# A change to a kernel

A Trainium2 kernel in raw Bass. Each change is traced through the code before it is run; then its result is given, and at the end why.

## The inputs

From the reference program:

~~~python
D_MODEL = 1024
BATCH = 1
SEQ = 256
DEPTH = 1
SSM_HEADS = 16
SSM_HEAD_DIM = 64
SSM_WIDTH = SSM_HEADS * SSM_HEAD_DIM
SSM_GROUPS = 2
SSM_STATE = 128
CONV_WIDTH = 4
CHUNK = 128
CONV_DIM = SSM_WIDTH + 2 * SSM_GROUPS * SSM_STATE
ATT_HEADS = 16
ATT_HEAD_DIM = 64
ATT_WIDTH = ATT_HEADS * ATT_HEAD_DIM
Q_BLOCK = 128
MIX_WIDTH = SSM_WIDTH + ATT_WIDTH
D_FF = 4 * D_MODEL
SPLITS = [SSM_WIDTH,
          SSM_WIDTH + CONV_DIM,
          SSM_WIDTH + CONV_DIM + SSM_HEADS,
          SSM_WIDTH + CONV_DIM + SSM_HEADS + ATT_WIDTH,
          SSM_WIDTH + CONV_DIM + SSM_HEADS + 2 * ATT_WIDTH,
          SSM_WIDTH + CONV_DIM + SSM_HEADS + 3 * ATT_WIDTH]
IN_COLS = SPLITS[-1] + ATT_HEADS
DEEPNORM_ALPHA = (2.0 * DEPTH) ** 0.25
DEEPNORM_BETA = (8.0 * DEPTH) ** -0.25
LN_EPS = 1e-5
RMS_EPS = 1e-5
DEPTH_2 = 2
N_MIXERS = 4
N_MEM = 256
EPS = 1e-6
NEG = -1e30
D_FF_2 = ((8 * D_MODEL // 3 + 255) // 256) * 256
POOL_WINDOWS = (2, 4, 8, 16)
NSA_HEADS = 16
def setup_inputs(seed=0):
    out = dict(first_inputs(seed))
    for name, value in second_inputs(seed + 1).items():
        if name != "x":
            out[name + "_2"] = value
    return out
def setup_inputs(seed=0):
    import zlib
    import numpy as np
    out = dict(_drawn_inputs(seed))
    spreads = {}
    factors = {'b_ada': 3.237,
     'conv_b': 8.0,
     'ssm_norm_w': 3.103,
     'attn_norm_w': 3.121,
     'ln1_b': 5.349,
     'ln2_b': 5.633,
     'ffn1_norm_2': 5.324,
     'mix_norm_2': 3.997,
     'xattn_norm_2': 8.0,
     'mem_norm_2': 8.0,
     'ffn2_norm_2': 6.377,
     'pool_b_2': 3.204,
     'nsa_cmp_pos_2': 2.68,
     'final_norm_2': 2.804}
    for name, (base, spread) in spreads.items():
        noise = np.random.default_rng([zlib.crc32(name.encode()), seed]).standard_normal(out[name].shape)
        drawn = base * np.exp(spread * noise) if base else spread * noise
        out[name] = __import__('jax').numpy.asarray(drawn.astype(out[name].dtype))
    for name, factor in factors.items():
        out[name] = (out[name] * factor).astype(out[name].dtype)
    return out
~~~

## The kernel

This version passes the check below. Parts that the changes do not touch are left out, as marked.

~~~python
from contextlib import ExitStack
import concourse.bass as bass
from concourse import mybir
F32 = mybir.dt.float32
F32R = mybir.dt.float32r
ACT = mybir.ActivationFunctionType
ALU = mybir.AluOpType
AX = mybir.AxisListType
P = 128
S = 256
D = 1024
KC = D // P
# ... lines 13 to 22 left out
RING = 4
SLOT = 2048
AHEAD = 2
SHARE = 8
# ... lines 27 to 74 left out
        self.name, self.slots, self.size, self.n0, self.j0 = name, slots, size, n0, j0
# ... lines 76 to 83 left out
def build(nc, w, xT_d, memT_d, par_d, rows_d, cond_d, out_d):
    st = plan()
# ... lines 86 to 88 left out
    with ctx:
        def sb(name, shape, dt=F32, stack=ctx):
            return stack.enter_context(nc.sbuf_tensor(name, shape, dt))
# ... lines 92 to 95 left out
        w_lo = [sb(f"w_lo{b}", [P, SLOT], F32R) for b in range(RING)]
        w_hi = [sb(f"w_hi{b}", [P, SLOT], F32R) for b in range(RING)]
        X = sb("X", [P, KC, S])
        x_hi = sb("x_hi", [P, KC, S], F32R)
        x_lo = sb("x_lo", [P, KC, S], F32R)
        memN = sb("memN", [P, KC, S])
        par = sb("par", [P, NPAR])
        rows = sb("rows", [P, 64])
        ident = sb("ident", [P, P])
        U = sb("U", [P, P])
        SG = sb("SG", [P, S])
        mask = sb("mask", [P, S])
# ... lines 108 to 113 stand in the diff
        mod1 = sb("mod1", [P, 48])
        ln_mod = sb("ln_mod", [P, 2, KC])
        R = sb("R", [P, S])
        Rs = sb("Rs", [P, S])
        RT = sb("RT", [P, 2])
        RTs = sb("RTs", [P, 2])
        acc = sb("acc", [P, S])
        icnt = sb("icnt", [P, 4, 16])
# ... lines 122 to 140 left out
        def place(name, shape, dt, kib):
            with ExitStack() as a:
                if kib:
                    sb(f"pad_{name}", [P, int(kib * 256)], F32, a)
                return sb(name, shape, dt, a)
# ... lines 146 to 159 left out
        T8 = place("T8", [P, KC, S], F32, 64)
# ... lines 161 to 167 left out
        mod_w2 = [place(f"mod_x{k}", [P, SLOT], F32, kib) for k, kib in enumerate((8, 40))]
        mh = place("mh", [P, KC, S], F32R, 48)
        ml = place("ml", [P, KC, S], F32R, 56)
        V0 = place("V0", [P, 2, D], F32, 16)
        xc = place("xc", [P, 2, D], F32, 48)
        Y = place("Y", [P, 2, D], F32, 56)
        BT = place("BT", [P, 2, P], F32, 72)
        xce = place("xce", [P, D], F32, 68)
# ... lines 176 to 179 left out
        V = place("V", [P, 2, D], F32, 48)
# ... lines 181 to 186 left out
        bk = place("bk", [P, CMP_J, G_KV, NCMP], F32, 56)
        bk_hi = [place(f"bk_hi{b}", [P, CMP_J, 60], F32R, 60 + 8 * b) for b in range(2)]
        bk_lo = [place(f"bk_lo{b}", [P, CMP_J, 60], F32R, 64 + 8 * b) for b in range(2)]
        Xk = place("Xk", [P, KC, S], F32, 40)
        Xv = place("Xv", [P, 2, D], F32, 8)
        LC = place("LC", [P, 2, H * NCMP], F32, 52)
# ... lines 193 to 200 stand in the diff
        G = [pb(f"G{b}") for b in range(2)]
        L = [pb(f"L{b}") for b in range(2)]
# ... lines 203 to 208 stand in the diff
            if key not in sems:
                sems[key] = sem(key)
            return sems[key]
        def nth(name, count):
            return (SHARED[name][1] if name in SHARED else 0) + count
        s_load = [sem(f"s_load{b}") for b in range(RING)]
        s_hi = sem("s_hi")
        s_lo = sem("s_lo")
        s_mm = sem("s_mm")
# ... lines 218 to 224 left out
        def mod_buffer(k):
            if k < MOD_FIRST:
                return mod_w[k % 4], (k % 4, 16 * (k // 4 + 1))
            k -= MOD_FIRST
            return mod_w2[k % 2], (4 + k % 2, 16 * (k // 2 + 1))
        beside_slots = {"fox": [("wouta", 0), ("wouta", 1), ("wouta", 2)],
# ... lines 231 to 248 stand in the diff
            return par[:, COL[name] + k:COL[name] + k + 1]
        def bc(ap, shape):
            return ap.broadcast_to(shape)
        class Chain:
            def __init__(self, eng, name):
                self.eng, self.sem, self.n = eng, q(name), 0
            def __call__(self, ins):
                self.n += 1
                ins.then_inc(self.sem, 1)
                self.eng.wait_ge(self.sem, self.n)
        def taken(eng, j, i=0, groups=4):
            eng.wait_ge(s_ev[j % 2], j // 2 + 1 + i * (groups // 2))
        def all_taken(eng, j):
            for back in (1, 2):
                taken(eng, j - back)
        def tiles2(bank):
            return bank[:, :].rearrange("p (f c) -> p f c", f=2)
# ... lines 266 to 269 left out
        def _(sp):
            sp.dma_start(memN[:], memT_d).then_inc(q("mem_in"), 16)
            sp.dma_start(par[:], par_d).then_inc(s_par, 16)
            def load(s, slot, i=0):
                n = s.n0 + slot
                if n >= RING:
                    sp.wait_ge(s_mm, n - RING + 1 + i * RING)
                sp.dma_start(raw[n % RING][:, 0:s.size], w[s.name][slot + i * RING]).then_inc(s_load[n % RING], 16)
            for s in st.values():
                turns = s.slots // RING
# ... lines 280 to 282 left out
                if s.name == "xo0":
                    sp.wait_ge(s_mm, st["f1out0"].n0 + 16)
# ... lines 285 to 301 left out
            for ft in range(KC):
                sp.wait_ge(q("final"), ft + 1)
                sp.dma_start(out_d[:, ft, :], T8[:, ft, :]).then_inc(s_out, 16)
            sp.wait_ge(s_out, 16 * KC)
        @block.tensor
        def _(pe):
            mm = nc.tensor.matmul
            def mm3(out, l_hi, l_lo, r_hi, r_lo, start, stop):
                mm(out, l_hi, r_hi, start=start, stop=False)
                mm(out, l_hi, r_lo, start=False, stop=False)
                return mm(out, l_lo, r_hi, start=False, stop=stop)
# ... lines 313 to 316 left out
            def gemm_a(s, slot, j, x_h, x_l, kn=KC, nf=2, k0=0, start=True, stop=True, cols=S,
# ... lines 318 to 320 left out
                wh = w_hi[n % RING][:, 0:kn * nf * P].rearrange("p (k f c) -> p k f c", k=kn, f=nf)
                wl = w_lo[n % RING][:, 0:kn * nf * P].rearrange("p (k f c) -> p k f c", k=kn, f=nf)
# ... lines 323 to 329 left out
                last.then_inc(s_mm, 1)
            def gemm_b(s, slot, j, x_h, x_l, width=256, ready=None, k0=0):
                n = s.n0 + slot
                slot_begins(s, slot, j, 0, 4)
                wh = w_hi[n % RING][:, 0:KC * width].rearrange("p (k c) -> p k c", k=KC)
                wl = w_lo[n % RING][:, 0:KC * width].rearrange("p (k c) -> p k c", k=KC)
                for t in range(2):
                    for k in range(KC):
                        if ready and t == 0:
                            pe.wait_ge(q(ready), nth(ready, k + 1))
                        tk = slice(t * P, t * P + P)
                        last = mm3(G[j % 2][:, t * width:(t + 1) * width], x_h[:, k0 + k, tk], x_l[:, k0 + k, tk],
                                   wh[:, k, :], wl[:, k, :], k == 0, k == KC - 1)
                last.then_inc(s_mm, 1)
            def share(attention_name, at_, x_h, x_l, ready=None):
                turn, part = divmod(at_, SHARE)
# ... lines 346 to 352 left out
                wh = w_hi[n % RING][:, :].rearrange("p (k c) -> p k c", k=KC)
                wl = w_lo[n % RING][:, :].rearrange("p (k c) -> p k c", k=KC)
# ... lines 355 to 365 left out
                if part == SHARE - 1:
                    last.then_inc(s_mm, 1)
            def mean(name, bank, by_token=False):
                pe.wait_ge(q(name + ".acc"), nth(name + ".acc", KC))
                last = mm(bank[:, 0:S], ones_d[:], acc[:], start=True, stop=True)
                last.then_inc(q(name + ".mean"), 1)
                if by_token:
                    for t in range(2):
                        last = mm(T[0][:, t:t + 1], acc[:, t * P:(t + 1) * P], ones_d[:, 0:1], start=True, stop=True)
                    last.then_inc(q(name + ".mean"), 1)
# ... lines 376 to 392 left out
            def attention(name, heads, hd, keys, qk, pv, beside=None):
                units = [(h, t) for h in range(heads) for t in range(2)]
                per = 512 // hd
                for step in range(len(units) + 2):
                    if step < len(units):
# ... lines 398 to 400 left out
                        qk(h, t, L[step % 2]).then_inc(q(name + ".qk"), 1)
                    if 1 <= step <= len(units):
# ... lines 403 to 408 left out
                        for c in range((nk + P - 1) // P):
                            w_ = min(P, nk - c * P)
# ... lines 411 to 413 left out
                    if step >= 2:
# ... lines 415 to 422 left out
                        for c in range(nch):
                            w_ = min(P, nk - c * P)
# ... lines 425 to 430 left out
            pe.wait_ge(q("mem.acc"), 1)
            mm(L[1][:, 0:S], ones_d[:], T8[:, 0, :], start=True, stop=True).then_inc(q("mem.var"), 1)
# ... lines 433 to 452 left out
            mm(L[1][:, H:2 * H], U[:], a_t[:, 1, :], start=True, stop=True).then_inc(q("ssm.cs"), 1)
# ... lines 454 to 474 left out
            def from_states():
                for g in range(2):
                    pe.wait_ge(q("ssm.st"), g + 1)
                    mm(L[g][:, :], XB[:, 10 + g, P:2 * P], STt[:, g, :], start=True, stop=True).then_inc(q("ssm.off"), 1)
# ... lines 479 to 518 left out
            pe.wait_ge(q("fox.zero"), 1)
# ... lines 520 to 528 left out
            def ffn_in(s, ready, after_first=None):
# ... lines 530 to 534 left out
                turns = s.slots // RING - 1
# ... lines 536 to 540 left out
            def ffn_out(s, hidden, chunks, per_slot):
                kn = chunks // 2
                def tile_of(g, i=0, first=False):
                    for part in range(2):
                        if first:
                            pe.wait_ge(q(hidden), nth(hidden, (part + 1) * kn // per_slot))
# ... lines 547 to 556 left out
            mean8("ffout", L[1], "ffout.sq8")
            def ffn(l, f, before):
                ffn_in(st[f"f{f}in{l}"], before + ".lo", lambda: mean(before, L[0]))
                ffn_out(st[f"f{f}out{l}"], f"f{f}in{l}.lo", HID2, 1)
            def xattn(l, before):
                name = f"xa{l}"
                j = {x: st[f"x{x}{l}"].j0 for x in "qo"}
                for slot in range(4):
                    gemm_a(st[f"xq{l}"], slot, j["q"] + slot, x_hi, x_lo,
                           ready=before + ".lo" if slot == 0 else None)
                    if slot == 0:
                        mean(before, L[0])
                all_taken(pe, j["o"])
                if l == 0:
                    pe.wait_ge(s_back, 32)
                def qk(h, t, bank):
                    for c in range(2):
                        last = mm(bank[:, 0:S], qT[:, 2 * h + c, t * P:(t + 1) * P], Xk[:, 2 * h + c, :],
                                  start=c == 0, stop=c == 1)
                    return last
                attention(name, XH, 256, lambda t: S, qk, lambda h, c: Xv[:, c, h * 256:(h + 1) * 256])
                transposes(name + "t", AO)
                for slot in range(4):
                    gemm_a(st[f"xo{l}"], slot, j["o"] + slot, hid_hi, hid_lo,
                           ready=name + "t.lo" if slot == 0 else None)
# ... lines 582 to 598 stand in the diff
            for slot in range(4):
                gemm_a(st["nq"], slot, st["nq"].j0 + slot, x_hi, x_lo,
                       ready="f1out1.lo" if slot == 0 else None)
                if slot == 0:
                    mean("f1out1", L[0], by_token=True)
            for name in ("nkc", "nvc", "nks", "nkw"):
                gemm_a(st[name], 0, st[name].j0, x_hi, x_lo)
            for name, width in (("nvs", 256), ("nvw", 256), ("ng", 48)):
                gemm_b(st[name], 0, st[name].j0, x_hi, x_lo, width=width)
            for b, name in enumerate(("cmpk", "cmpv")):
                pe.wait_ge(q("nsa.bk"), b + 1)
                for slot in range(2):
# ... lines 611 to 613 left out
                    wh = w_hi[n % RING][:, :].rearrange("p (k c) -> p k c", k=KC)
                    wl = w_lo[n % RING][:, :].rearrange("p (k c) -> p k c", k=KC)
                    for k in range(KC):
                        last = mm3(G[s.j0 % 2][0:GB, 0:256], bk_hi[b][:, KC * slot + k, :], bk_lo[b][:, KC * slot + k, :],
                                   wh[:, k, :], wl[:, k, :], slot == 0 and k == 0, slot == 1 and k == KC - 1)
                    last.then_inc(s_mm, 1)
            gemm_a(st["xk1"], 0, st["xk1"].j0, x_hi, x_lo, ready="mem1.lo")
# ... lines 621 to 663 left out
            pe.wait_ge(q("nsa.zero"), 2)
# ... lines 665 to 680 left out
        def _(act):
# ... lines 682 to 684 left out
            def split(s, slot, i=0):
                n = s.n0 + slot
                act.wait_ge(s_load[n % RING], 16 * (n // RING + 1) + 16 * i)
                act_(w_hi[n % RING][:, 0:s.size], raw[n % RING][:, 0:s.size], ACT.Copy).then_inc(s_hi, 1)
            def splits_to(k):
                while at[0] <= min(k, len(split_order) - 1):
                    split(*split_order[at[0]])
                    at[0] += 1
            def result(s, slot, i=0):
                act.wait_ge(s_mm, s.n0 + slot + 1 + i * RING)
            def root(name, bank, eps, event=".mean", count=1, out=Rs[:]):
                act.wait_ge(q(name + event), nth(name + event, count))
                act_(out, bank, ACT.Sqrt, bias=eps[:]).then_inc(q(name + ".root"), 1)
            def copies(s, outs, func=ACT.Copy, scale=1.0):
                for slot in range(s.slots):
                    splits_to(s.n0 + slot + AHEAD)
                    result(s, slot)
                    act_(outs(slot), tiles2(G[(s.j0 + slot) % 2]), func, scale=scale).then_inc(s_ev[(s.j0 + slot) % 2], 1)
            def row_squares(name, src, junk):
                act.wait_ge(q(name + ".in"), nth(name + ".in", 1))
                for t in range(2):
                    act_(junk, src[:, t, :], ACT.Square, accum_out=rtok[:, t:t + 1]).then_inc(q(name + ".ss"), 1)
                    act.wait_ge(q(name + ".ss"), nth(name + ".ss", t + 1))
                act_(rtoks[:], rtok[:], ACT.Sqrt, bias=eps1[:], scale=1.0 / D).then_inc(q(name + ".root"), 1)
            def features_hi(name, chunk0, gain=None):
                for b in range(4):
                    act.wait_ge(q(name + ".tr"), nth(name + ".tr", b + 1))
                    for f in range(2):
                        ft = 2 * b + f
                        act_(hid_hi[:, chunk0 + ft, :], T[b % 2][:, f * S:(f + 1) * S], ACT.Copy,
                             scale=pc(gain, ft) if gain else 1.0).then_inc(q(name + ".hi"), 1)
            def beside(attention_name, u, out):
                turn, part = divmod(u, SHARE)
                slots = beside_slots[attention_name]
                if turn < len(slots) and part < 4:
# ... lines 720 to 725 left out
                    last = act_(w_hi[n % RING][:, c], raw[n % RING][:, c], ACT.Copy)
                    if part == 3:
                        last.then_inc(s_hi, 1)
                        at[0] += 1
                if out and part == 0 and 1 <= turn <= len(slots):
                    take_mem(*slots[turn - 1])
            def take_mem(name, slot):
                j = st[name].j0 + slot
                result(st[name], slot)
                act_(mem_out(name, slot), tiles2(G[j % 2]), ACT.Copy).then_inc(s_ev[j % 2], 1)
            def attention(name, heads, keys, base, beside_=lambda u: None):
                for u in range(2 * heads):
# ... lines 738 to 741 left out
                    nk, col = keys(t), base + t * heads + h
                    act_(Pr[u % 2][:, 0:nk], Lm[u % 2][:, 0:nk], ACT.Exp, bias=nmax[:, col:col + 1], scale=-1.0,
                         accum_out=ssum[:, col:col + 1]).then_inc(q(name + ".p"), 1)
                    beside_(u)
                beside_(2 * heads)
            def hi_and_squares(name, ft, gain, squares=True):
                if gain:
# ... lines 749 to 755 stand in the diff
                        taken(act, s.j0 + g)
                    else:
# ... lines 758 to 763 stand in the diff
                    if chunks == 2:
                        result(s, slot, i)
                        act_(sg[slot % 2][:, :], G[j % 2][:, :], ACT.Relu).then_inc(s_ev[j % 2], 1)
                    else:
                        taken(act, j, i)
                        act_(sg[slot % 2][:, 0:S], gu[slot % 2][:, 0, :], ACT.Silu).then_inc(q(s.name + ".sg"), 1)
                    act.wait_ge(q(s.name + ".h"), nth(s.name + ".h", slot + 1 + i * RING))
                    c0 = chunks * slot + i * (chunks * RING)
                    act_(hid_hi[:, bass.ds(c0, chunks), :], hb[slot % 2][:, 0:width].rearrange("p (k c) -> p k c", k=chunks),
                         ACT.Copy).then_inc(q(s.name + ".hi"), 1)
                for slot in range(4):
                    splits_to(s.n0 + slot + AHEAD)
                    if slot == 0 and before:
                        root(before, L[0][:, 0:S], eps2)
                    slot_(slot)
                turns = (s.slots - AHEAD) // RING - 1
                with act.Fori(0, turns) as i:
# ... lines 781 to 783 left out
                at[0] += turns * RING
                for slot in range(4 + 4 * turns, s.slots):
# ... lines 786 to 788 left out
            act_(T8[:], memN[:], ACT.Square).then_inc(q("mem.sq"), 1)
# ... lines 790 to 793 left out
            for ft in range(KC):
                act.wait_ge(q("mem0.t"), ft + 1)
                act_(mh[:, ft, :], T8[:, ft, :], ACT.Copy).then_inc(q("mem0.hi"), 1)
# ... lines 797 to 800 left out
            for ft in range(KC):
                act.wait_ge(q("h0.t"), ft + 1)
                act_(x_hi[:, ft, :], T8[:, ft, :], ACT.Copy).then_inc(q("h0.hi"), 1)
# ... lines 804 to 808 left out
            def exps():
# ... lines 810 to 812 left out
                act_(tok["e"][:], tok["mag"][:], ACT.Exp, scale=-1.0).then_inc(q("ssm.exp"), 1)
# ... lines 814 to 839 left out
            act_(BT[:], L[0][:, 0:S].rearrange("p (g c) -> p g c", g=2), ACT.Copy).then_inc(q("ssm.bts"), 1)
            z_silu(0)
            for b in range(4):
# ... lines 843 to 846 left out
                act_(XsT[:, t, fh * 512:(fh + 1) * 512], T[b % 2][:, :], ACT.Copy).then_inc(q("ssm.xt"), 1)
# ... lines 848 to 852 left out
            act_(dend[:], L[1][:, 0:H], ACT.Exp).then_inc(q("ssm.ex"), 1)
            act_(dout[:], L[1][:, H:2 * H], ACT.Exp).then_inc(q("ssm.ex"), 1)
            for u in range(8):
# ... lines 856 to 859 left out
                if u == 3:
                    for g in range(2):
                        act.wait_ge(q("ssm.state"), g + 1)
                        act_(STt[:, g, :], G[g][:, :], ACT.Copy).then_inc(q("ssm.st"), 1)
# ... lines 864 to 881 left out
            act_(X[:], X[:], ACT.Copy, scale=ALPHA).then_inc(q("wout.ax"), 1)
# ... lines 883 to 886 left out
            def layer_norm(name, s, after, nf, per):
                if name != "wout":
                    act.wait_ge(q("ln1.x"), 1)
                    act_(X[:], X[:], ACT.Copy, scale=ALPHA).then_inc(q(name + ".ax"), 1)
                for g in range(KC // nf):
                    splits_to(s.n0 + g * per + per - 1 + AHEAD)
                for ft in range(KC):
                    act.wait_ge(q(name + ".cent"), ft + 1)
                    act_(T8[:, ft, :], X[:, ft, :], ACT.Square).then_inc(q(name + ".sq8"), 1)
                root(name, L[1][:, 0:S], eps1, ".var")
                for ft in range(KC):
                    act.wait_ge(q(name + ".xn"), ft + 1)
                    after(ft)
            def after1(ft):
                if ft == 0:
                    act.wait_ge(q("ln1.mod"), 1)
                act_(T8[:, ft, :], X[:, ft, :], ACT.Identity, bias=ln_mod[:, 1, ft:ft + 1], scale=ln_mod[:, 0, ft:ft + 1])\
                    .then_inc(q("ln1.t"), 1)
                act.wait_ge(q("ln1.t"), ft + 1)
                act_(x_hi[:, ft, :], T8[:, ft, :], ACT.Copy).then_inc(q("ln1.hi"), 1)
            def after2(ft):
                if ft % 2 == 0:
                    own(act_(X[:, ft, :], X[:, ft, :], ACT.Identity, bias=pc("ln2_b", ft), scale=pc("ln2_g", ft)))
# ... lines 910 to 915 left out
            def xattn(l, before):
                name = f"xa{l}"
                for slot in range(4):
                    splits_to(st[f"xq{l}"].n0 + slot + AHEAD)
                    if slot == 0:
                        root(before, L[0][:, 0:S], eps2)
                attention(name, XH, lambda t: S, 0)
# ... lines 923 to 934 stand in the diff
            residual("f2out0", st["f2out0"], lambda ft: ("ffn1", 8 + ft), 1, 2)
            ffn_in(st["f1in1"], "f2out0", 256, 1)
            residual("f1out1", st["f1out1"], lambda ft: ("mix", 8 + ft), 1, 2)
            splits_to(st["nq"].n0 + AHEAD)
            root("f1out1", L[0][:, 0:S], eps2)
            root("f1out1", T[0][:, 0:2], eps2, count=2, out=RTs[:])
            for slot in range(1, 4):
                splits_to(st["nq"].n0 + slot + AHEAD)
            def both_halves(s, turn, dst, shift):
# ... lines 944 to 946 left out
                for half in range(2):
                    for to in range(2):
                        d_ = shift * to
                        a_, b_ = slice(half * 64, half * 64 + 64), slice(to * 64, to * 64 + 64)
                        last = act_(dst(to)[b_, half:G_KV:2, 0:S - d_], gu[turn % 2][a_, :, d_:S], ACT.Copy)
                last.then_inc(q("nsa.halves"), 1)
            for b, name in enumerate(("nkc", "nvc")):
# ... lines 954 to 956 left out
                act_(bk_hi[b][:], bk[:].rearrange("p j g n -> p j (g n)"), ACT.Copy).then_inc(q("nsa.bkh"), 1)
            for b, (name, dst) in enumerate((("nks", ks), ("nkw", kw))):
                splits_to(st[name].n0 + AHEAD)
                both_halves(st[name], 2 + b, lambda to: dst[:, to], 0)
            for name, out in (("nvs", vs), ("nvw", vw)):
# ... lines 962 to 964 left out
                if name == "nvs":
                    act.wait_ge(q("nsa.rt"), 1)
# ... lines 967 to 975 left out
            for ft in range(KC):
                act_(x_hi[:, ft, :], memN[:, ft, :], ACT.Copy, scale=pc("mem", 8 + ft)).then_inc(q("mem1.hi"), 1)
            for b, name in enumerate(("cmpk", "cmpv")):
# ... lines 979 to 982 left out
                act_(GH[b][0:GB, :], G[s.j0 % 2][0:GB, 0:256], ACT.Gelu_apprx_tanh).then_inc(s_ev[s.j0 % 2], 1)
            splits_to(st["xk1"].n0 + AHEAD)
            act.wait_ge(q("nsa.ht"), 1)
            act_(HG[:], T[0][:, 0:2 * GB].rearrange("p (k n) -> p k n", k=2), ACT.Copy).then_inc(q("nsa.hx"), 1)
# ... lines 987 to 1002 left out
            for t in range(2):
                for half in range(2):
# ... lines 1005 to 1007 left out
                    act_(AO[:, t, :].rearrange("p (h two d) -> p two h d", two=2, d=HD)[:, half], h8((O, L)[t][half][:, :]),
                         ACT.Copy).then_inc(q("nc.o"), 1)
# ... lines 1010 to 1022 left out
        def _(dve):
# ... lines 1024 to 1026 left out
            def modulation_half(k, f):
                w_, load = mod_buffer(k)
                if f == 0:
                    dve.wait_ge(q(f"ada_load{load[0]}"), load[1])
                part = w_[:, f * D:(f + 1) * D]
# ... lines 1032 to 1054 left out
            def split(s, slot, i=0):
                b = (s.n0 + slot) % RING
                dve.wait_ge(s_hi, s.n0 + slot + 1 + i * RING)
                v.tensor_tensor(w_lo[b][:, 0:s.size], raw[b][:, 0:s.size], w_hi[b][:, 0:s.size].bitcast(F32),
                                ALU.subtract).then_inc(s_lo, 1)
            def splits_to(k):
                while at[0] <= min(k, len(split_order) - 1):
                    split(*split_order[at[0]])
                    at[0] += 1
            def result(s, slot, i=0):
                dve.wait_ge(s_mm, s.n0 + slot + 1 + i * RING)
# ... lines 1066 to 1068 left out
            def inverse(name):
                dve.wait_ge(q(name + ".root"), nth(name + ".root", 1))
                own(v.reciprocal(R[:], Rs[:]))
            def row_scale(name, src):
                dve.wait_ge(q(name + ".root"), nth(name + ".root", 1))
# ... lines 1074 to 1077 left out
            def features_lo(name, chunk0, gain=None):
                for b in range(4):
                    dve.wait_ge(q(name + ".hi"), nth(name + ".hi", 2 * b + 2))
                    for f in range(2):
                        ft = 2 * b + f
                        v.scalar_tensor_tensor(hid_lo[:, chunk0 + ft, :], T[b % 2][:, f * S:(f + 1) * S],
                                               pc(gain, ft) if gain else 1.0, hid_hi[:, chunk0 + ft, :].bitcast(F32),
                                               ALU.mult, ALU.subtract).then_inc(q(name + ".lo"), 1)
                    dve.wait_ge(q(name + ".lo"), nth(name + ".lo", 2 * b + 2))
                    dve.nop().then_inc(q(name + ".tev"), 1)
            def beside(attention_name, step):
                turn, part = divmod(step, SHARE)
# ... lines 1090 to 1102 left out
            def attention(name, heads, hd, keys, masks, base, take, beside_=lambda step: None):
                units = [(h, t) for h in range(heads) for t in range(2)]
                per = 512 // hd
                for step in range(len(units) + 2):
                    if step < len(units):
# ... lines 1108 to 1112 left out
                        v.tensor_tensor_reduce(out=Lm[step % 2][:, 0:nk], in0=L[step % 2][:, 0:nk], in1=masks(t),
                                               scale=-1.0, scalar=3e38, op0=ALU.add, op1=ALU.min,
# ... lines 1115 to 1127 left out
                    if step >= 3 and (step - 1) % (2 * per) == 0:
                        half = (step - 1) // (2 * per) - 1
                        for t in range(2):
                            dve.wait_ge(q(name + ".pv"), nth(name + ".pv", 2 * per * (half + 1) - 1 + t))
                            cols = slice(base + t * heads + half * per, base + t * heads + (half + 1) * per)
                            own(v.reciprocal(rs[:, 0:per], ssum[:, cols]))
# ... lines 1134 to 1137 left out
            def plain_take(name, per):
                def take(half, t):
                    v.tensor_tensor(out_view(half, t).rearrange("p (h d) -> p h d", h=per),
                                    O[t][:, :].rearrange("p (h d) -> p h d", h=per),
                                    bc(rs[:, 0:per].unsqueeze(2), [P, per, 512 // per]), ALU.mult)\
                        .then_inc(q(name + ".o"), 1)
                return take
            def residual(name, s, nf, per, factor, gain):
                def lo(ft):
                    dve.wait_ge(q(name + ".hi"), nth(name + ".hi", ft + 1))
                    v.scalar_tensor_tensor(x_lo[:, ft, :], X[:, ft, :], pc(*gain(ft)), x_hi[:, ft, :].bitcast(F32),
                                           ALU.mult, ALU.subtract).then_inc(q(name + ".lo"), 1)
# ... lines 1150 to 1158 stand in the diff
                        src = G[j % 2][:, 0:nf * S].rearrange("p (f c) -> p f c", f=nf)
                    for f in range(nf):
                        ft = g * nf + f
                        last = v.scalar_tensor_tensor(X[:, ft, :], src[:, f, :],
                                                      factor if isinstance(factor, float) else factor(ft),
                                                      X[:, ft, :], ALU.mult, ALU.add)
                    last.then_inc(q("pmix.u") if s.name == "pool" else s_ev[j % 2], 1)
                    if gain and g:
                        for f in range(nf):
                            lo((g - 1) * nf + f)
                if gain:
                    for f in range(nf):
                        lo(KC - nf + f)
            def ffn_in(s, before, width, chunks):
                def lo(slot, i=0):
                    dve.wait_ge(q(s.name + ".hi"), nth(s.name + ".hi", slot + 1 + i * RING))
                    c0 = chunks * slot + i * (chunks * RING)
                    v.tensor_tensor(hid_lo[:, bass.ds(c0, chunks), :],
                                    hb[slot % 2][:, 0:width].rearrange("p (k c) -> p k c", k=chunks),
                                    hid_hi[:, bass.ds(c0, chunks), :].bitcast(F32), ALU.subtract)\
# ... lines 1179 to 1203 left out
                turns = (s.slots - AHEAD) // RING - 1
# ... lines 1205 to 1216 left out
            v.tensor_tensor(T8[:, 0, :], T8[:, 0, :], T8[:, 1, :], ALU.add).then_inc(q("mem.acc"), 1)
            dve.wait_ge(s_par, 16)
            dve.wait_ge(q("mem.root"), 1)
# ... lines 1220 to 1239 left out
            for ft in range(KC + 1):
                if ft < KC:
                    v.tensor_scalar(T8[:, ft, :], X[:, ft, :], mod1[:, 8 + ft:9 + ft], mod[:, ft:ft + 1],
                                    ALU.mult, ALU.add).then_inc(q("h0.t"), 1)
                if ft:
                    dve.wait_ge(q("h0.hi"), ft)
                    v.tensor_tensor(x_lo[:, ft - 1, :], T8[:, ft - 1, :], x_hi[:, ft - 1, :].bitcast(F32),
                                    ALU.subtract).then_inc(q("h0.lo"), 1)
# ... lines 1248 to 1257 left out
            def steps_and_gates():
# ... lines 1259 to 1272 left out
                v.tensor_tensor(a_t[:], dt_t[:], bc(negA[:].unsqueeze(1), [P, 2, H]), ALU.mult).then_inc(q("ssm.a"), 1)
# ... lines 1274 to 1299 left out
            v.tensor_tensor(xce[:].rearrange("p (h d) -> p h d", h=H), xc[:, 0, :].rearrange("p (h d) -> p h d", h=H),
                            bc(dend[:].unsqueeze(2), [P, H, HD]), ALU.mult).then_inc(q("ssm.xce"), 1)
            dve.wait_ge(q("ssm.cbm"), 1)
            for u in range(9):
# ... lines 1304 to 1307 left out
                if u and u % 2 == 0:
# ... lines 1309 to 1313 left out
                    v.tensor_tensor(Y[:, c, cols], O[g][:, :], Y[:, c, cols], ALU.add).then_inc(q("ssm.yo"), 1)
# ... lines 1315 to 1333 left out
            def beside_fox(step):
                slot, part = divmod(step, SHARE)
# ... lines 1336 to 1343 left out
            dve.nop().then_inc(q("foxt.in"), 1)
# ... lines 1345 to 1348 left out
            def layer_norm(name, s, gate0, nf, per):
# ... lines 1350 to 1354 left out
                dve.wait_ge(q(name + ".mean"), nth(name + ".mean", 1))
                for ft in range(KC):
                    v.tensor_tensor(X[:, ft, :], X[:, ft, :], L[0][:, 0:S], ALU.subtract).then_inc(q(name + ".cent"), 1)
                dve.wait_ge(q(name + ".cent"), KC)
                inverse(name)
            def normalised(name, ft):
                v.tensor_tensor(X[:, ft, :], X[:, ft, :], R[:], ALU.mult).then_inc(q(name + ".xn"), 1)
# ... lines 1362 to 1364 left out
            v.tensor_tensor(ln_mod[:, 1, :], ln_mod[:, 1, :], mod[:, 24:32], ALU.add).then_inc(q("ln1.mod"), 1)
# ... lines 1366 to 1380 left out
            for ft in range(0, KC, 2):
                dve.wait_ge(q("ffout.xn"), ft + 2)
                v.tensor_scalar(X[:, ft + 1, :], X[:, ft + 1, :], pc("ln2_g", ft + 1), pc("ln2_b", ft + 1),
                                ALU.mult, ALU.add).then_inc(q("ln2.odd"), 1)
            for ft in range(KC):
                dve.wait_ge(q("ln2.hi"), nth("ln2.hi", ft + 1))
                v.scalar_tensor_tensor(x_lo[:, ft, :], X[:, ft, :], pc("ffn1", ft), x_hi[:, ft, :].bitcast(F32),
                                       ALU.mult, ALU.subtract).then_inc(q("ln2.lo"), 1)
            def scaled_queries(s, scale, before):
                for slot in range(4):
                    j = s.j0 + slot
                    splits_to(s.n0 + slot + AHEAD)
                    if slot == 0:
                        inverse(before)
                    result(s, slot)
                    v.scalar_tensor_tensor(qT[:, 2 * slot:2 * slot + 2, :], tiles2(G[j % 2]), scale,
                                           bc(R[:].unsqueeze(1), [P, 2, S]), ALU.mult, ALU.mult).then_inc(s_ev[j % 2], 1)
            def xattn(l, before):
                name = f"xa{l}"
                scaled_queries(st[f"xq{l}"], 0.0625, before)
                attention(name, XH, 256, lambda t: S, lambda t: bc(zero[:], [P, S]), 0, plain_take(name, 2))
                dve.wait_ge(q(name + ".o"), nth(name + ".o", 4))
                dve.nop().then_inc(q(name + "t.y"), 1)
                features_lo(name + "t", 0)
# ... lines 1405 to 1425 stand in the diff
            ffn_in(st["f1in1"], "f2out0", 256, 1)
            residual("f1out1", st["f1out1"], 1, 2, 0.5, lambda ft: ("mix", 8 + ft))
            scaled_queries(st["nq"], 0.125, "f1out1")
            dve.wait_ge(q("f1out1.root"), nth("f1out1.root", 2))
            v.reciprocal(RT[:], RTs[:]).then_inc(q("nsa.rt"), 1)
            def scaled_keys(s, turn):
                if turn >= 2:
                    dve.wait_ge(q("nsa.halves"), turn - 1)
                result(s, 0)
                v.tensor_tensor(gu[turn % 2][:], tiles2(G[s.j0 % 2]), bc(R[:].unsqueeze(1), [P, 2, S]), ALU.mult)\
                    .then_inc(s_ev[s.j0 % 2], 1)
            for b, name in enumerate(("nkc", "nvc")):
# ... lines 1438 to 1443 left out
                for hj in range(2):
                    last = v.tensor_tensor(bk[:, 8 * hj:8 * hj + 8], Zr[:, 0:16:2, :, hj:hj + NCMP],
                                           bc(par[:, pos + 8 * hj:pos + 8 * hj + 8].unsqueeze(2).unsqueeze(3),
                                              [P, 8, G_KV, NCMP]), ALU.add)
                last.then_inc(q("nsa.blk"), 1)
                dve.wait_ge(q("nsa.bkh"), b + 1)
                v.tensor_tensor(bk_lo[b][:], bk[:].rearrange("p j g n -> p j (g n)"), bk_hi[b][:].bitcast(F32),
                                ALU.subtract).then_inc(q("nsa.bk"), 1)
# ... lines 1452 to 1456 left out
            for ft in range(KC):
                dve.wait_ge(q("mem1.hi"), ft + 1)
                v.scalar_tensor_tensor(x_lo[:, ft, :], memN[:, ft, :], pc("mem", 8 + ft), x_hi[:, ft, :].bitcast(F32),
                                       ALU.mult, ALU.subtract).then_inc(q("mem1.lo"), 1)
# ... lines 1461 to 1463 left out
            def gated_take(name, branch):
                def take(half, t):
                    g_ = gates[:, t, 24 * half + branch:24 * half + 24:3]
# ... lines 1467 to 1506 left out
            dve.nop().then_inc(q("nsat.y"), 1)
# ... lines 1508 to 1518 left out
        def _(pool):
            g_ = nc.gpsimd
            own = Chain(pool, "pool_own")
            def select(out, pattern, cm, op, fill, base=0):
                own(g_.affine_select(out=out, in_=out, compare_op=op, fill=fill, base=base, pattern=pattern,
                                     channel_multiplier=cm))
            def zeros(name, even, odd):
                if name == "fox":
                    pool.wait_ge(q("ssmt.tr"), 4)
                else:
                    pool.wait_ge(s_mm, st["f1out1"].n0 + 16)
                    pool.wait_ge(q("f1out1.acc"), nth("f1out1.acc", KC))
                own(g_.memset(even[HD:P], 0.0))
                own(g_.memset(odd[0:HD], 0.0))
                g_.nop().then_inc(q(name + ".zero"), 1)
            def load_modulation(k):
                w_, load = mod_buffer(k)
# ... lines 1536 to 1539 left out
                g_.dma_start(w_[:], w["ada"][k]).then_inc(q(f"ada_load{load[0]}"), 16)
# ... lines 1541 to 1557 left out
            g_.nop().then_inc(q("consts"), 1)
# ... lines 1559 to 1563 left out
            g_.nop().then_inc(q("ssm.pad"), 1)
# ... lines 1565 to 1597 left out
            def sums(name, src, event, count=lambda k: k + 1):
                for ft in range(KC):
                    event(ft)
                    if ft == 0:
                        ins = g_.tensor_copy(acc[:], src[:, 0, :])
                    else:
                        pool.wait_ge(q(name + ".acc"), nth(name + ".acc", ft))
                        ins = g_.tensor_tensor(acc[:], acc[:], src[:, ft, :], ALU.add)
                    ins.then_inc(q(name + ".acc"), 1)
            def squares(name):
                sums(name, T8, lambda ft: pool.wait_ge(q(name + ".sq"), nth(name + ".sq", ft + 1)))
# ... lines 1609 to 1621 stand in the diff
            squares("f1out1")
            zeros("nsa", ks[:, 0], ks[:, 1])
            zeros("nsa", kw[:, 0], kw[:, 1])
            pool.wait_ge(q("nc.o"), 4)
            for name in ("ns", "nw"):
                for k in range(4):
                    half, t = divmod(k, 2)
                    pool.wait_ge(q(name + ".o"), nth(name + ".o", k + 1))
                    view = AO[:, t, half * 512:(half + 1) * 512]
                    g_.tensor_tensor(view, view, Ot[t][:], ALU.add).then_inc(q("nsa.sum"), 1)
# ... lines 1632 to 1726 left out
~~~

## The check

Each version is built for the chip and then run in the instruction-level simulator with its race detector on. The run must end, and the outputs must be finite and agree with the reference within bounds. A version can fail by a data race, a semaphore race, a deadlock, NaN or inf, wrong values, a read of memory that it has not written, or a refusal by the build. The simulator fills memory that was never written with NaN and refuses most reads of bytes that still belong to an earlier tile.

## Change 1, to the kernel above

~~~diff
--- before.py
+++ after.py
@@ -108,6 +108,7 @@
         ones_d = sb("ones_d", [P, P])
         ones = sb("ones", [P, P])
         zero = sb("zero", [P, 1])
+        early = sb("early", [P, 1])
         eps1 = sb("eps1", [P, 1])
         eps2 = sb("eps2", [P, 1])
         mod = sb("mod", [P, 48])
@@ -193,8 +194,8 @@
         HX = place("HX", [P, 2, HB], F32, 54)
         VB = place("VB", [P, 512], F32, 56)
         GH = [place(f"GH{b}", [GB, 256], F32, 58 + b) for b in range(2)]
-        wa = place("wa", [P, KC, S], F32, 16)
-        wb = place("wb", [P, KC, S], F32, 24)
+        UT = place("UT", [P, 2, D], F32, 22)
+        band = place("band", [P, 4, 3 * P], F32, 54)
         arena = sb("arena", [P, 80 * 256])
         def pb(name):
             return ctx.enter_context(nc.psum_tensor(name, [P, 512], F32))
@@ -203,6 +204,7 @@
         T = [pb(f"T{b}") for b in range(2)]
         O = [pb(f"O{b}") for b in range(2)]
         pool_bank = T + O
+        mix_bank = G + [L[1], L[0]]
         sems = {}
         def q(name):
             key = SHARED[name][0] if name in SHARED else name.replace(".", "_")
@@ -231,18 +233,6 @@
                         "ns": [("xk1", 2), ("xk1", 3), ("xv1", 0)], "nw": [("xv1", 1), ("xv1", 2)]}
         def mem_out(name, slot):
             return Xk[:, 2 * slot:2 * slot + 2, :] if name == "xk1" else Xv[:, :, slot * 256:(slot + 1) * 256]
-        def window_sums(own, eng, c0, c1, turns):
-            src = T8
-            for g, dst in enumerate(turns):
-                w_, c = 1 << g, slice(max(c0, 2 * g), c1)
-                own(eng.tensor_copy(dst[:, c, 0:w_], src[:, c, 0:w_]))
-                own(eng.tensor_tensor(dst[:, c, w_:S], src[:, c, w_:S], src[:, c, 0:S - w_], ALU.add))
-                src = dst
-        def window_means(own, eng, g):
-            dst, c = (wa, wb)[g % 2], slice(2 * g, 2 * g + 2)
-            own(eng.tensor_tensor(dst[:, c, 0:16], dst[:, c, 0:16], bc(icnt[:, g, :].unsqueeze(1), [P, 2, 16]), ALU.mult))
-            own(eng.tensor_scalar(dst[:, c, 16:S], dst[:, c, 16:S], 1.0 / (2 << g), None, ALU.mult))
-            own(eng.tensor_tensor(dst[:, c, :], dst[:, c, :], T8[:, c, :], ALU.subtract))
         def xbc_slot(slot):
             return (slot + 4) % 6
         def pc(name, k=0):
@@ -582,17 +572,31 @@
             ffn(0, 1, "ln2")
             s = st["pool"]
             pe.wait_ge(s_lo, s.n0 + 1)
-            wh = w_hi[s.n0 % RING][:, :].rearrange("p (g k f c) -> p g k f c", g=4, k=2, f=2)
-            wl = w_lo[s.n0 % RING][:, :].rearrange("p (g k f c) -> p g k f c", g=4, k=2, f=2)
+            wh = w_hi[s.n0 % RING][:, :].rearrange("p (g k c) -> p g k c", g=4, k=2)
+            wl = w_lo[s.n0 % RING][:, :].rearrange("p (g k c) -> p g k c", g=4, k=2)
             for g in range(4):
-                if g == 3:
-                    mean("f1out0", L[0])
+                if g == 2:
+                    pe.wait_ge(q("f1out0.acc"), nth("f1out0.acc", KC))
+                    for t in range(2):
+                        last = mm(L[0][:, t:t + 1], acc[:, t * P:(t + 1) * P], ones_d[:, 0:1], start=True, stop=True)
+                    last.then_inc(q("f1out0.mean"), 1)
                 pe.wait_ge(q("f1out0.lo"), nth("f1out0.lo", 2 * g + 2))
+                for t in range(2):
+                    for k in range(2):
+                        tk = slice(t * P, t * P + P)
+                        last = mm3(pool_bank[g][:, t * S:(t + 1) * S], x_hi[:, 2 * g + k, tk], x_lo[:, 2 * g + k, tk],
+                                   wh[:, g, k, :], wl[:, g, k, :], k == 0, k == 1)
+                last.then_inc(q("pmix.mm") if g < 3 else s_mm, 1)
+            all_taken(pe, st["xq0"].j0)
+            pe.wait_ge(q("pmix.band"), 1)
+            for g in range(4):
+                pe.wait_ge(q(f"pmix.u{g % 2}"), g // 2 + 1)
                 for f in range(2):
-                    for k in range(2):
-                        last = mm3(pool_bank[g][:, f * S:(f + 1) * S], wh[:, g, k, f, :], wl[:, g, k, f, :],
-                                   x_hi[:, 2 * g + k, :], x_lo[:, 2 * g + k, :], k == 0, k == 1)
-                last.then_inc(q("pmix.mm") if g < 3 else s_mm, 1)
+                    c = slice((2 * g + f) * P, (2 * g + f + 1) * P)
+                    mm(mix_bank[g][:, f * S:(f + 1) * S], UT[:, 0, c], band[:, g, 0:S], start=True, stop=False)
+                    last = mm(mix_bank[g][:, f * S + P:(f + 1) * S], UT[:, 1, c], band[:, g, S:S + P],
+                              start=False, stop=True)
+                last.then_inc(q("pmix.y"), 1)
             xattn(0, "pool")
             ffn(0, 2, "xo0")
             ffn(1, 1, "f2out0")
@@ -749,7 +753,7 @@
                     act_(x_hi[:, ft, :], X[:, ft, :], ACT.Copy, scale=pc(*gain(ft))).then_inc(q(name + ".hi"), 1)
                 if squares:
                     act_(T8[:, ft, :], X[:, ft, :], ACT.Square).then_inc(q(name + ".sq"), 1)
-            def residual(name, s, gain, nf, per):
+            def residual(name, s, gain, nf, per, after=None):
                 for g in range(KC // nf):
                     if s.name != "pool":
                         splits_to(s.n0 + g * per + per - 1 + AHEAD)
@@ -758,6 +762,8 @@
                         act.wait_ge(q("pmix.u"), g + 1)
                     for f in range(nf):
                         hi_and_squares(name, g * nf + f, gain)
+                    if after:
+                        after(g)
             def ffn_in(s, before, width, chunks):
                 def slot_(slot, i=0):
                     j = s.j0 + slot
@@ -923,12 +929,26 @@
                 features_hi(name + "t", 0)
                 residual(f"xo{l}", st[f"xo{l}"], lambda ft: ("ffn2", 8 * l + ft), 2, 1)
             ffn_in(st["f1in0"], "ln2", 256, 1)
-            residual("f1out0", st["f1out0"], lambda ft: ("mix", ft), 1, 2)
-            root("f1out0", L[0][:, 0:S], eps2)
-            splits_to(st["pool"].n0 + AHEAD)
-            for ft in range(KC):
+            def pool_bias(ft):
                 act.wait_ge(q("f1out0.lo"), nth("f1out0.lo", ft + 1))
                 act_(X[:, ft, :], X[:, ft, :], ACT.Identity, bias=pool_bs[:, ft:ft + 1]).then_inc(q("pmix.x"), 1)
+            def two_back(ft):
+                if ft >= 2:
+                    pool_bias(ft - 2)
+                if ft == 6:
+                    act_(early[:], zero[:], ACT.Sqrt)
+            residual("f1out0", st["f1out0"], lambda ft: ("mix", ft), 1, 2, two_back)
+            pool_bias(6)
+            root("f1out0", L[0][:, 0:2], eps2, out=RTs[:])
+            act.wait_ge(q("pmix.rt"), 1)
+            for g in (0, 2):
+                act.wait_ge(q("pmix.mm"), g + 1)
+                for t in range(2):
+                    last = act_(UT[:, t, g * S:(g + 1) * S], pool_bank[g][:, t * S:(t + 1) * S], ACT.Copy,
+                                scale=RT[:, t:t + 1])
+                last.then_inc(q("pmix.u0"), 1)
+            pool_bias(7)
+            splits_to(st["pool"].n0 + AHEAD)
             residual("pool", st["pool"], lambda ft: ("xattn", ft), 2, 0)
             xattn(0, "pool")
             ffn_in(st["f2in0"], "xo0", 256, 1)
@@ -1150,9 +1170,11 @@
                 for g in range(KC // nf):
                     j = s.j0 + g
                     if s.name == "pool":
-                        if g < 2:
-                            dve.wait_ge(q(f"pmix.p{g}"), 1)
-                        src = (wa, wb)[g % 2][:, 2 * g:2 * g + 2, :]
+                        if g == 1:
+                            pool_tokens(3)
+                        dve.wait_ge(q("pmix.x"), 2 * g + 2)
+                        dve.wait_ge(q("pmix.y"), g + 1)
+                        src = tiles2(mix_bank[g])
                     else:
                         splits_to(s.n0 + g * per + per - 1 + AHEAD)
                         result(s, g * per + per - 1)
@@ -1405,21 +1427,21 @@
                 residual(f"xo{l}", st[f"xo{l}"], 2, 1, 1.0, lambda ft: ("ffn2", 8 * l + ft))
             ffn_in(st["f1in0"], "ln2", 256, 1)
             residual("f1out0", st["f1out0"], 1, 2, 0.5, lambda ft: ("mix", ft))
-            inverse("f1out0")
-            splits_to(st["pool"].n0 + AHEAD)
-            for g in range(4):
+            dve.wait_ge(q("f1out0.root"), nth("f1out0.root", 1))
+            v.reciprocal(RT[:], RTs[:]).then_inc(q("pmix.rt"), 1)
+            dve.wait_ge(q("pmix.rt"), 1)
+            def pool_tokens(g):
                 if g < 3:
                     dve.wait_ge(q("pmix.mm"), g + 1)
                 else:
                     result(st["pool"], 0)
-                v.tensor_tensor(T8[:, 2 * g:2 * g + 2, :], tiles2(pool_bank[g]), bc(R[:].unsqueeze(1), [P, 2, S]),
-                                ALU.mult).then_inc(q("pmix.h"), 1)
-            dve.wait_ge(q("pmix.h"), 4)
-            window_sums(own, v, 4, KC, (wa, wb, wa, wb))
-            window_means(own, v, 2)
-            window_means(own, v, 3)
-            dve.wait_ge(q("pmix.x"), KC)
+                for t in range(2):
+                    last = v.tensor_scalar(UT[:, t, g * S:(g + 1) * S], pool_bank[g][:, t * S:(t + 1) * S],
+                                           RT[:, t:t + 1], None, ALU.mult)
+                last.then_inc(q("pmix.u1"), 1)
+            pool_tokens(1)
             residual("pool", st["pool"], 2, 0, lambda ft: pc("pool_s", ft), lambda ft: ("xattn", ft))
+            splits_to(st["pool"].n0 + AHEAD)
             xattn(0, "pool")
             ffn_in(st["f2in0"], "xo0", 256, 1)
             residual("f2out0", st["f2out0"], 1, 2, 0.5, lambda ft: ("ffn1", 8 + ft))
@@ -1609,13 +1631,18 @@
             sums("wout", X, lambda ft: taken(pool, st["woutb"].j0 + ft // 2))
             sums("ffout", X, lambda ft: taken(pool, st["ffout"].j0 + ft))
             squares("ln2")
+            own(g_.memset(band[:], 1.0))
+            for g in range(4):
+                last_in = (2 << g) - 1
+                for part, width in ((band[:, g, 0:S], S), (band[:, g, S:S + P], P)):
+                    select(part, [[1, width]], -1, ALU.is_ge, 0.0)
+                    select(part, [[-1, width]], 1, ALU.is_ge, 0.0, base=last_in)
+                own(g_.tensor_tensor(band[:, g, 0:16], band[:, g, 0:16], icnt[:, g, :], ALU.mult))
+                own(g_.tensor_scalar(band[:, g, 16:S + P], band[:, g, 16:S + P], 1.0 / (2 << g), None, ALU.mult))
+                own(g_.tensor_tensor(band[:, g, 0:P], band[:, g, 0:P], ident[:], ALU.subtract))
+                own(g_.tensor_tensor(band[:, g, S:S + P], band[:, g, S:S + P], ident[:], ALU.subtract))
+            g_.nop().then_inc(q("pmix.band"), 1)
             squares("f1out0")
-            pool.wait_ge(q("f1out0.acc"), nth("f1out0.acc", KC))
-            pool.wait_ge(q("pmix.h"), 2)
-            window_sums(own, g_, 0, 4, (wa, wb))
-            for g in range(2):
-                window_means(own, g_, g)
-                g_.nop().then_inc(q(f"pmix.p{g}"), 1)
             squares("pool")
             squares("xo0")
             squares("f2out0")
~~~

### Trace

1. The hunks, in order.
- `early` [P,1] is added in SBUF.
- `wa`, `wb` (16 to 32 KiB of the arena) give way to `UT` (22 to 30) and `band` (54 to 60).
- `mix_bank = G + [L[1], L[0]]` names four PSUM banks. The window helpers go.
- PE: the pool product becomes token-major into `pool_bank`; a per-token mean goes into `L[0][:, 0:2]`; band matmuls go into `mix_bank`. Semaphores `pmix.mm`, `s_mm`, `pmix.band`, `pmix.u0`, `pmix.u1`, `pmix.y`.
- ACT: `residual` takes `after`; bias moves two tiles back; a Sqrt goes to `early`; `RTs`; `UT` for g = 0 and 2; `splits_to` moves.
- DVE: `RT`; `UT` for g = 1 and 3; the pool residual reads `mix_bank`; `splits_to` moves.
- Pool engine: builds `band`; the window work goes.

2. Algebra of the first product. `mm3(out, x_hi, x_lo, wh, wl)` with x as the stationary operand gives [128 tokens, 256 features]. The new view `(g k c)` with c = 256 is the old `(g k f c)` with f and c merged, so the weights are the same bytes. For g = 3, t = 1, the chunks are 6 and 7 and the output is `O[1][:, 256:512]`. The start for t = 1 clears the bank's bits, but the t = 0 group is finished by then, and only bits are cleared. Correct.

3. Algebra of the band. For column j and partition p, the selects keep j − p ≥ 0 and `last_in` + p − j ≥ 0, so 0 ≤ j − p ≤ w − 1 with w = 2, 4, 8, 16. Columns 0 to 15 are multiplied by `icnt`, the rest by 1/w. The part at S:S+P holds sources 128 to 255 against destinations 128 to 255, all scaled by 1/w, which is right as no destination there is below 16. `ident` is subtracted on both diagonal blocks. That is mean minus self, as `window_means` computed it.

4. Second product. `UT[:, 0, c]` against 256 columns starts; `UT[:, 1, c]` against 128 columns adds into `f * S + P`. Is the add an add? The first matmul set the bits on all 256 columns, so yes. For f = 1 the start clears the bits of f = 0, which is finished. Columns 0:128 never receive `stop=True`; the Trainium skill's PSUM page states that `last_mm` behaves as 0x0, so the stored values do not depend on it. All operands are F32 in SBUF and 256 columns fit one bank.

5. Mean and root. PE at g = 2 waits for `f1out0.acc` at KC, writes two columns of `L[0]`, and increments `f1out0.mean` once, the count `mean` gave. `root(... out=RTs[:])` increments `f1out0.root` once; DVE waits for that, writes `RT`, increments `pmix.rt`, and waits for it itself before using `RT` as a scalar. ACT also waits for `pmix.rt`. Dropping `inverse` leaves `R` stale, but the next printed reader is `scaled_queries(..., "pool")`, which begins with `inverse(before)`.

6. Deadlock by hand. ACT at ft = 2 does `pool_bias(0)`, waiting for `f1out0.lo` ≥ 1. DVE issues lo(0) after its group 1, and ACT has already passed `taken` for group 2. At ft = 7 it waits for lo ≥ 6, issued after group 6. No loop. After that ACT waits for lo 7, the mean, `pmix.rt`, `pmix.mm` ≥ 1 and ≥ 3; PE's g = 2 needs lo ≥ 6 and the accumulator, neither held by ACT. DVE does `pool_tokens(1)` on `pmix.mm` ≥ 2, then residual g = 0 on `pmix.x` ≥ 2 and `pmix.y` ≥ 1. PE's g = 0 needs only `u0` ≥ 1. DVE then does `pool_tokens(3)` on `s_mm`, incremented before any band matmul, giving `u1` = 2 for PE's g = 3. PE's g = 2 takes `u0` = 2 from ACT. `pmix.x` reaches 8 by `pool_bias(7)`, before ACT's pool residual. The order closes.

7. Moved splits. The last f1out0 trip calls `splits_to(n0 + 15 + 2)`, covering the pool slot (n0 + 16) and the next. PE's `s_lo` wait for the pool therefore does not depend on the moved call. ACT's moved split waits on a load that needs `s_mm` values PE reaches without the band stage; DVE's later split follows the residual, and nothing in the residual waits for it.

8. G reuse. Could xq0's first matmul overwrite G while DVE reads it as `mix_bank`? `all_taken(pe, st["xq0"].j0)` covers f1out0's evictions before the band writes. Afterwards `s_ev` does not count the mix reads. The line that matters is `ready=before + ".lo"`: pool.lo ≥ 1 is incremented by lo(0), which DVE issues after the STTs of g = 0 and g = 1, and the PSUM page states VectorE's queue is strict FIFO, an issue statement. For G[0] the chain is explicit: `pmix.u` ≥ 1, hi, lo. For G[1] it rests on DVE finishing g = 1 before lo(0). The VectorE page says the next operation does not start until the pipe empties, though it warns this is no data-visibility fence and excepts instructions that are not held. Here the concern is a finished read, not visibility of a write, and a later completion count is what reports it. The bank of slot 1 gets a full chain through `mean`, which needs pool.acc of KC.

9. Other banks. `L[0]` as `mix_bank[3]` is written after `u1` ≥ 2, hence after the root read. T[0] and O[0] are read by ACT, T[1] and O[1] by DVE, each after `pmix.mm` or `s_mm`; PE's next use follows u0 and u1 at 2. L[0] is next written by `mean("pool")`, after pool.acc of KC, which needs `pmix.u` ≥ 4.

10. X, x_hi, T8, acc. ACT's bias writes `X[ft]` after DVE's lo read it and after ACT's own reads. DVE's update waits for `pmix.x` ≥ 2g + 2. ACT's new `x_hi` follows `pmix.u`, thus `pmix.y`, thus all PE reads of the old `x_hi`. T8 is rewritten after the pool engine's f1out0 sums, through mean and root; acc likewise.

11. Arena. The second FFN has 2816 / 128 = 22 chunks, 22 KiB per hidden tensor. `UT` at 22 to 30 lies inside the old `wa`/`wb` range and is written later than f1out0's mean. `band` is written earlier, after `squares("ln2")`, while f1in0 may run. Does it touch a live buffer? T8 starts at 64. Printed tenants of 54 to 60 (`mh`, `ml`, `V`, `Y`, `LC`, `HX`, `VB`, `GH`, `bk`) belong to other phases. The first FFN's reads end before ln2.sq by the chain of evictions. The places of `hb`, `sg`, `gu`, `hid_hi` and `hid_lo` are left out, so this rests on no printed conflict. Later writers there follow PE results of xq0.

12. Small operands. `early` is written from `zero`, never read. GpSimd touches no PSUM here: `band`, `icnt`, `ident` are SBUF. Each step of the band goes through `own`, which waits. `tensor_scalar(..., None, ALU.mult)` and a [P,1] scale on Copy match existing forms. Semaphores: three names go, five come; the printed total cannot be formed.

13. Forecast. Arithmetic, counts and banks agree. The riskiest new accesses are the early `band` writes at 54 to 60, whose unseen neighbours cannot be checked, and xq0's write over G[1], closed by `ready=before + ".lo"` and DVE order. No fault follows from the printed lines, so a pass is expected; a data race is the leading alternative.

Verdict before the run: it passes the check (chance of passing: 83 in 100).

### Result

The version passed the check. It also gave the right result on a Trainium2 chip.

## Why change 1 passed

A near version failed with a data race:

~~~text
PsumBankConflict: PSUM bank conflict (core 0): DVE READ(T0) and the earlier Activation READ(T0) both use PSUM bank 4, partitions 0-31, and nothing orders them: the earlier instruction is Activation instruction #418 and engine DVE is only synchronized with Activation instructions through #417.
Prior Instruction I-11278 : ACT Activation wait:S[pmix_mm]>=1 out=[dt.float32@UT_set:[[2048, 128], [1, 256]]] in=[dt.float32@T0_set:[[512, 128], [1, 256]], 0, dt.float32@RT_set:[[2, 128], [1, 1]], 0] func=ActivationFunctionType.Copy  update:S[pmix_u0]++1
[cut]
~~~

From that version to this one:

~~~diff
--- before.py
+++ after.py
@@ -591,6 +591,5 @@
             pe.wait_ge(q("pmix.band"), 1)
             for g in range(4):
-                pe.wait_ge(q("pmix.u0"), g + 1)
-                pe.wait_ge(q("pmix.u1"), g + 1)
+                pe.wait_ge(q(f"pmix.u{g % 2}"), g // 2 + 1)
                 for f in range(2):
                     c = slice((2 * g + f) * P, (2 * g + f + 1) * P)
@@ -943,10 +942,10 @@
             root("f1out0", L[0][:, 0:2], eps2, out=RTs[:])
             act.wait_ge(q("pmix.rt"), 1)
-            for g in range(4):
-                if g < 3:
-                    act.wait_ge(q("pmix.mm"), g + 1)
-                else:
-                    result(st["pool"], 0)
-                act_(UT[:, 0, g * S:(g + 1) * S], pool_bank[g][:, 0:S], ACT.Copy, scale=RT[:, 0:1]).then_inc(q("pmix.u0"), 1)
+            for g in (0, 2):
+                act.wait_ge(q("pmix.mm"), g + 1)
+                for t in range(2):
+                    last = act_(UT[:, t, g * S:(g + 1) * S], pool_bank[g][:, t * S:(t + 1) * S], ACT.Copy,
+                                scale=RT[:, t:t + 1])
+                last.then_inc(q("pmix.u0"), 1)
             pool_bias(7)
             splits_to(st["pool"].n0 + AHEAD)
@@ -1172,6 +1171,6 @@
                     j = s.j0 + g
                     if s.name == "pool":
-                        if g < 2:
-                            pool_half(g + 2)
+                        if g == 1:
+                            pool_tokens(3)
                         dve.wait_ge(q("pmix.x"), 2 * g + 2)
                         dve.wait_ge(q("pmix.y"), g + 1)
@@ -1432,13 +1431,14 @@
             v.reciprocal(RT[:], RTs[:]).then_inc(q("pmix.rt"), 1)
             dve.wait_ge(q("pmix.rt"), 1)
-            def pool_half(g):
+            def pool_tokens(g):
                 if g < 3:
                     dve.wait_ge(q("pmix.mm"), g + 1)
                 else:
                     result(st["pool"], 0)
-                v.tensor_scalar(UT[:, 1, g * S:(g + 1) * S], pool_bank[g][:, S:2 * S], RT[:, 1:2], None, ALU.mult)\
-                    .then_inc(q("pmix.u1"), 1)
-            pool_half(0)
-            pool_half(1)
+                for t in range(2):
+                    last = v.tensor_scalar(UT[:, t, g * S:(g + 1) * S], pool_bank[g][:, t * S:(t + 1) * S],
+                                           RT[:, t:t + 1], None, ALU.mult)
+                last.then_inc(q("pmix.u1"), 1)
+            pool_tokens(1)
             residual("pool", st["pool"], 2, 0, lambda ft: pc("pool_s", ft), lambda ft: ("xattn", ft))
             splits_to(st["pool"].n0 + AHEAD)
~~~

The easiest place to break is the first evacuation of `pool_bank`, where ACT and DVE work at the same time. The near version split each bank by columns: ACT read `pool_bank[g][:, 0:S]` and `pool_half` read `pool_bank[g][:, S:2 * S]`. Both were released by the same count (`pmix.mm`, or `s_mm` for g = 3), and nothing ordered one reader against the other. Its message names that pair on T0, bank 4: a DVE read against an Activation read.

The deciding rule stands in the message and in the Trainium skill's PSUM page: two engines may not use one bank and quadrant at once. Disjoint columns do not help, and two reads count.

Here the split is by bank. `for g in (0, 2)` gives ACT `T[0]` and `O[0]`; `pool_tokens(1)` and `pool_tokens(3)` give DVE `T[1]` and `O[1]`. Each engine takes both token halves, so no bank has two readers. PE follows with `pe.wait_ge(q(f"pmix.u{g % 2}"), g // 2 + 1)`: `u0` at 1 and 2 for g = 0 and 2, `u1` at 1 and 2 for g = 1 and 3. Each increment sits on the second half's instruction, so PE waits for the whole `UT` group. The band product then lands in `mix_bank`, which shares no bank with `pool_bank`.

The trace in hindsight. The forecast was right. Step 9 decided it: "T[0] and O[0] are read by ACT, T[1] and O[1] by DVE", which the loops confirm. It did not spell out that two reads of disjoint columns would already conflict, the near version's fault. No step's conclusion is false. One detail of step 11 is: its list of printed tenants of 54 to 60 KiB names `LC`, which starts at 52 and takes under 2 KiB, and omits `xc`, which holds 48 to 56; both belong to other phases, so the conclusion stands. Step 11 rested on the left-out places of the FFN buffers; step 8 left the parity of xq0's first bank open, and it leaned on DVE queue order for G[1]. The pass reports no conflict for `band` or for xq0's writes over G, and the chip gave the right result.

To carry over. When a change shares the evacuation of PSUM between ACT and DVE, list the reading engine for each bank and quadrant: splitting one bank by columns conflicts even for two reads unless a semaphore orders them, while giving each engine whole banks does not.
